# A change to a kernel

A Trainium2 kernel in raw Bass. Each change is traced through the code before it is run; then its result is given, and at the end why.

## The inputs

From the reference program:

~~~python
D_MODEL = 2048
BATCH = 1
SEQ = 256
DEPTH = 2
CHUNK = 64
Q_BLOCK = 128
HEAD_DIM = 128
N_HEADS = D_MODEL // HEAD_DIM
H_SB = N_HEADS // 3
H_FOX = N_HEADS // 3
H_DIFF = N_HEADS - H_SB - H_FOX
MIX_WIDTH = N_HEADS * HEAD_DIM
DIFF_HALF = HEAD_DIM // 2
N_IN = 3 * MIX_WIDTH + H_FOX
N_EXPERTS = 16
N_GROUPS = 4
EXPERTS_PER_GROUP = N_EXPERTS // N_GROUPS
TOP_K = 2
D_EXPERT = D_MODEL // 4
EPS = 1e-6
kernel_name = 'hybrid_diff_sb_fox_groupmoe_trunk'
_drawn_inputs = setup_inputs
def setup_inputs(seed: int = 0) -> dict:
    key = jax.random.key(seed)
    ks = jax.random.split(key, 24)
    f32 = jnp.float32
    nrm = lambda k, shape, sc: jax.random.normal(k, shape, f32) * sc
    gain = lambda k, shape: 1.0 + 0.02 * jax.random.normal(k, shape, f32)
    res_scale = (2.0 * DEPTH) ** -0.5
    return {
        'x': jax.random.normal(ks[0], (BATCH, SEQ, D_MODEL), f32),
        'attn_norm': gain(ks[1], (DEPTH, D_MODEL)),
        'w_in': nrm(ks[2], (DEPTH, D_MODEL, N_IN), D_MODEL ** -0.5),
        'b_forget': jax.random.uniform(ks[3], (DEPTH, H_FOX), f32, 1.0, 6.0),
        'qnorm_diff': gain(ks[4], (DEPTH, DIFF_HALF)),
        'knorm_diff': gain(ks[5], (DEPTH, DIFF_HALF)),
        'lam_q1': nrm(ks[6], (DEPTH, DIFF_HALF), 0.1),
        'lam_k1': nrm(ks[7], (DEPTH, DIFF_HALF), 0.1),
        'lam_q2': nrm(ks[8], (DEPTH, DIFF_HALF), 0.1),
        'lam_k2': nrm(ks[9], (DEPTH, DIFF_HALF), 0.1),
        'subln_diff': gain(ks[10], (DEPTH, HEAD_DIM)),
        'onorm_sb': gain(ks[11], (DEPTH, HEAD_DIM)),
        'qnorm_fox': gain(ks[12], (DEPTH, HEAD_DIM)),
        'knorm_fox': gain(ks[13], (DEPTH, HEAD_DIM)),
        'onorm_fox': gain(ks[14], (DEPTH, HEAD_DIM)),
        'w_out': nrm(ks[15], (DEPTH, MIX_WIDTH, D_MODEL), MIX_WIDTH ** -0.5 * res_scale),
        'ffn_norm': gain(ks[16], (DEPTH, D_MODEL)),
        'w_router': nrm(ks[17], (D_MODEL, N_EXPERTS), D_MODEL ** -0.5),
        'router_bias': nrm(ks[18], (N_EXPERTS,), 0.01),
        'w_gate': nrm(ks[19], (DEPTH, N_EXPERTS, D_MODEL, D_EXPERT), D_MODEL ** -0.5),
        'w_up': nrm(ks[20], (DEPTH, N_EXPERTS, D_MODEL, D_EXPERT), D_MODEL ** -0.5),
        'w_down': nrm(ks[21], (DEPTH, N_EXPERTS, D_EXPERT, D_MODEL), D_EXPERT ** -0.5 * res_scale),
    }
def setup_inputs(seed=0):
    import zlib
    import numpy as np
    out = dict(_drawn_inputs(seed))
    spreads = {}
    factors = {}
    for name, (base, spread) in spreads.items():
        noise = np.random.default_rng([zlib.crc32(name.encode()), seed]).standard_normal(out[name].shape)
        drawn = base * np.exp(spread * noise) if base else spread * noise
        out[name] = jnp.asarray(drawn.astype(out[name].dtype))
    for name, factor in factors.items():
        out[name] = (out[name] * factor).astype(out[name].dtype)
    return out
~~~

## The kernel

This version passes the check below. Parts that the changes do not touch are left out, as marked.

~~~python
from contextlib import ExitStack, contextmanager
import numpy as np
import concourse.bass as bass
from concourse import mybir
F32 = mybir.dt.float32
F32R = mybir.dt.float32r
I32 = mybir.dt.int32
U32 = mybir.dt.uint32
ALU = mybir.AluOpType
ACT = mybir.ActivationFunctionType
AX = mybir.AxisListType.X
P = 128
D, SEQ, DEPTH = 2048, 256, 2
NT = SEQ // P
NC = D // P
HD = 128
# ... lines 17 to 20 left out
FPAD = HC + 1
NE, NG, F = 16, 4, D // 4
EG = NE // NG
EPS = 1e-6
SLOTS = P // 2
STACK = 2 * SLOTS
BIG = 1e30
NOWHERE = 1048576.0
COLS = 512
UNIT = 4 * COLS
HALF = UNIT // 2
PART = 2 * D * F // (P * UNIT)
IN_UNITS = WIN * D // (P * UNIT)
OUT_UNITS = D * D // (P * UNIT)
EXP_UNITS = 3 * D * F // (P * UNIT)
NBLOCKS = (IN_UNITS + OUT_UNITS) // 4
# ... lines 37 to 44 left out
HEADS = [(g, i) for i in range(HA) for g in "abc" if i < {"a": HA, "b": HB, "c": HC}[g]]
QKV = {"a": (QA, KA, VA), "b": (QB, KB, VB), "c": (QC, KC, VC)}
MIX = {"a": 0, "b": HA, "c": HA + HB}
KIND = [g for g, _ in HEADS]
NORM_AT = [sum({"a": 4, "b": 0, "c": 2}[g] for g in KIND[:i]) for i in range(NH + 1)]
NORMS = NORM_AT[NH]
LATE = NH - 8
Q_AT = [3 * HD * i if i < LATE else 3 * HD * LATE + 2 * HD * (i - LATE) for i in range(NH)]
K_AT = [q + HD for q in Q_AT]
V_AT = [3 * HD * i + 2 * HD if i < LATE else 3 * HD * LATE + HD * (2 * (NH - LATE) + i - LATE) for i in range(NH)]
SPAN = P + SEQ
# ... lines 56 to 71 left out
IN_HALVES, OUT_HALVES = 2 * IN_UNITS, 2 * OUT_UNITS
HALVES = IN_HALVES + OUT_HALVES
# ... lines 74 to 79 left out
def steps_at(after, late=None):
    at = {}
# ... lines 82 to 102 left out
MIXED = {91: (0,), 92: (1,), 93: (2,), 94: (3,), 97: (4,), 98: (5,), 100: (6, 7)}
MIX_BANK = (0, 1, 0, 1, 2, 3, 2, 3)
# ... lines 105 to 112 stand in the diff
GATE_SIGMOID = {False: GATE_OUT[False] + 2, True: GATE_OUT[True] + 1}
GATE_SILU = {False: GATE_OUT[False] + 4, True: GATE_OUT[True] + 2}
# ... lines 115 to 118 left out
JOIN_BANK = (0, 6, 0, 2)
STORE = {PLAN[False].rindex("d") + DEEP_CUT - 3 * PART + k: n for n, k in enumerate((0, 1, 3, 5))}
def part_slot(h, first=False):
# ... lines 122 to 144 left out
    return t
FIXED = {
# ... lines 147 to 153 stand in the diff
    "qk_banked": (NH, 0), "qkT_ready": (NH, 0), "s_banked": (NH, 0), "z_ready": (HB, 0),
    "soft_ready": (HB, 0), "keep_ready": (HB, 0), "sum_ready": (HB, 0), "a_ready": (HB, 0),
    "aT_ready": (HB, 0), "neg_max": (HA + HC, 0), "exps_ready": (HA + HC, 0), "weights_ready": (HA, 0),
    "sums_ready": (HC, 0), "m_banked": (NH, 0), "wT_ready": (HA + HC, 0), "o_banked": (NH, 0),
# ... lines 158 to 164 stand in the diff
    def __init__(self, e, sems, start=None, counted=()):
        self.e, self.sems = e, sems
# ... lines 167 to 174 left out
    def due(self, k, n=1):
        e = self.e
        self.n[k] = self.n.get(k, 0) + n
        if k in self.reg:
            if k not in self.base:
                self.base[k] = e.snap(self.reg[k])
            value = self.base[k] + self.n[k]
        else:
            a, b = FIXED[k]
            value = self.start.get(k, 0) + self.n[k] + self.layer * a
            if b:
                if "rounds" not in self.base:
                    self.base["rounds"] = e.snap(self.rounds)
                value = value + self.base["rounds"] * b
        return value
    def fence(self):
        self.e.sem_inc(self.sems["fence"], 1)
    def by(self, k, n):
        return self.due(k, n - self.n.get(k, 0))
# ... lines 194 to 225 left out
        e.wait_ge(self.sems["again_ready"], self.due("again_ready"))
# ... lines 227 to 229 left out
            e.sem_inc(self.sems["again_read"], 1)
# ... lines 231 to 244 left out
def trunk(nc, x_in, in_units, forget_w, out_units, expert_units, norms, small_in, const_in, router_in,
          rows_dram, picks_dram, out):
    with ExitStack() as ctx:
# ... lines 248 to 251 left out
        bank = [ctx.enter_context(nc.psum_tensor(f"bank{i}", [P, COLS], F32)) for i in range(8)]
# ... lines 253 to 256 left out
        rows = sb("rows", [P, NT, D])
        wide = sb("wide", [P, D])
# ... lines 259 to 269 left out
        stat = sb("stat", [P, 3, NT, NORMS])
# ... lines 271 to 285 left out
        def table(at, width, form=None, **sizes):
# ... lines 287 to 291 left out
        info = table(352, 4 * NT * NE, "p (t n k) -> p t n k", t=NT, k=4)
        slots = table(480, 4 * NE, "p (n k) -> p n k", k=4)
# ... lines 294 to 300 left out
        ident, after, upto = cst("ident"), cst("after"), cst("upto")
        before, ones = cst("before"), cst("ones")
        strict = const[:, CN["before"][0]:CN["before2"][1]]
        score = wide[:, 0:4 * SPAN].rearrange("p (a b n) -> p a b n", a=2, b=2)
        chosen = wide[:, :].rearrange("p (t n s) -> p t n s", t=NT, n=NE)
        router_raw = rows[:, 0, 0:NC * NE].rearrange("p (c n) -> p c n", c=NC)
        spare = proj[:, :, :].rearrange("p t n -> p (t n)")
        ring = [raw[:, j, :] for j in range(RAW)] + [spare[:, j * UNIT:(j + 1) * UNIT] for j in range(DEEP - RAW)]
        gathered = [spare[0:SLOTS, (4 + b) * D:(5 + b) * D] for b in range(2)]
        picked = [spare[:, 4 * D:5 * D], spare[:, 5 * D:6 * D], rows[:, 1, :], wide[:, :]]
        last_rows = rows[SLOTS:STACK, 0, :]
        back = [table(192, P), table(852, P)]
# ... lines 313 to 318 stand in the diff
        weights = [wT[:, i % 2, :] if i < LATE
                   else proj[:, i % 2, (i - LATE) // 2 * SPAN:((i - LATE) // 2 + 1) * SPAN] for i in range(NH)]
        squares = wide[:, 4 * SPAN:4 * SPAN + NT * 2 * HD]
# ... lines 322 to 327 left out
        S = {n: sem(n) for n in (
            "start_landed const_landed x_landed out_stored router_ready hi_ready lo_ready cut_free block_out "
            "xt_banked xt_hi xt_lo gate_out gate_turned up_out up_turned sigmoid act_ready act_hi act_lo "
            "out_ready out_free proj_free "
            "act_done dve_done fence").split() + [k for k in FIXED if k not in ("cut_free", "block_out", "raw_landed5", "raw_landed7")]}
# ... lines 333 to 343 left out
        def _(e):
# ... lines 345 to 351 left out
            def load(units, at, slots=RAW, behind=RAW):
                for j in range(slots):
                    e.wait_ge(S["lo_ready"], t_.due("lo_ready", 2) + 2 * (DEEP - (behind if j < RAW else slots)))
# ... lines 355 to 447 left out
        def _(e):
            act_ = nc.scalar.activation
# ... lines 450 to 453 left out
            def cut(h, slots=RAW, first=0):
# ... lines 455 to 458 left out
                act_(wh[:, h % CUT, :], ring[j][:, h % 2 * HALF:(h % 2 + 1) * HALF], ACT.Copy)\
                    .then_inc(S["hi_ready"], 1)
            def part_cut(h, at, first=False):
# ... lines 462 to 465 left out
                act_(high[part_slot(h, first)], ring[j][:, h % 2 * HALF:(h % 2 + 1) * HALF], ACT.Copy)\
# ... lines 467 to 474 stand in the diff
                    last = act_(xh[:, c, :], bank[m][:, c % 2 * SEQ:(c % 2 + 1) * SEQ], ACT.Copy,
                                scale=gain(c))
                last.then_inc(S["t_hi"], 1)
            def layer_gain(k):
                return lambda c: gains[:, k, c:c + 1]
# ... lines 480 to 482 left out
            act_(rt[:, :, 0:NE], router_raw, ACT.Copy).then_inc(S["router_ready"], 1)
            e.wait_ge(S["router_ready"], 2)
            e.wait_ge(S["x_landed"], 16 * NT)
            for layer in t_.layers():
                e.wait_ge(S["gains_ready"], t_.due("gains_ready"))
                def query(i):
                    e.wait_ge(S["qk_banked"], t_.by("qk_banked", i + 1))
                    scale = {"a": (sml("gqa"), sml("gka")), "b": (float(HD) ** -0.5, 1.0),
                             "c": (sml("gqc"), sml("gkc"))}[KIND[i]]
                    for k in range(2):
                        last = act_(qkT[:, i % 2, k, :], turned_qk_bank[:, k * SEQ:(k + 1) * SEQ], ACT.Copy,
                                    scale=scale[k])
                    last.then_inc(S["qkT_ready"], 1)
                def stick_scores(i):
                    b = i % 2
                    e.wait_ge(S["s_banked"], t_.by("s_banked", i + 1))
                    if i >= 2:
                        e.wait_ge(S["m_banked"], t_.by("m_banked", i - 1))
                    act_(score[:, b, 1, :], score_bank[0][:, 0:SPAN], ACT.Abs).then_inc(S["act_done"], 1)
                    act_(score[:, b, 0, :], score_bank[0][:, 0:SPAN], ACT.Copy).then_inc(S["z_ready"], 1)
# ... lines 503 to 508 left out
                def exps(i):
                    b = i % 2
                    e.wait_ge(S["neg_max"], t_.due("neg_max"))
                    for k in range(2 if KIND[i] == "a" else 1):
                        for t, r in enumerate(ROWS):
                            c = 2 * t + k
                            last = act_(score[:, b, k, r], score[:, b, k, r], ACT.Exp,
                                        bias=soft[:, i % 3, 1, c:c + 1],
                                        accum_out=soft[:, i % 3, 2, c:c + 1])
# ... lines 518 to 527 left out
                def output(i):
# ... lines 529 to 531 left out
                    for t in range(NT):
                        scale = inv_sum[:, HEADS[i][1], t:t + 1] if KIND[i] == "c" else 1.0
# ... lines 534 to 538 left out
                def head_squares(j):
                    e.wait_ge(S["block_out"], t_.by("block_out", j + 1))
                    for i in NORMED[j]:
# ... lines 542 to 544 left out
                        for t in range(NT):
                            for k in range(parts):
                                at, n = Q_AT[i] + k * (2 * HD // parts), 2 * HD // parts
                                to = t * 2 * HD + k * n
                                last = act_(squares[:, to:to + n], proj[:, t, at:at + n], ACT.Square,
                                            accum_out=stat[:, 0, t, NORM_AT[i] + k:NORM_AT[i] + k + 1])
                        last.then_inc(S["sq_ready"], 1)
                def during(n):
                    if n in (5, 6):
                        if n == 5:
                            e.wait_ge(S["x_ready"], t_.due("x_ready", NT))
                        ins = square_rows(slice(0, D), 0, (n - 5,))
# ... lines 557 to 592 left out
                    if n == HALVES - 4:
                        e.wait_ge(S["block_out"], t_.by("block_out", NBLOCKS - 1))
                        square_rows(slice(0, D - COLS), 1)
                for g in range(NC // 2):
                    turned_hi(g, layer_gain(0), 4 + g % 4)
                    cut(g)
                    if g == 3:
                        e.wait_ge(S["small_landed"], t_.due("small_landed", 32))
                        act_(fc[:, :, 0:FPAD], fcr[:, :, :], ACT.Copy).then_inc(S["f_hi"], 1)
                for n in range(NC // 2 - LEAD, HALVES):
                    if n + LEAD < HALVES:
                        cut(n + LEAD)
                    during(n)
                e.wait_ge(S["block_out"], t_.by("block_out", NBLOCKS))
                e.wait_ge(S["x_ready"], t_.due("x_ready", NT))
                square_rows(slice(D - COLS, D), 0).then_inc(S["rows_squared"], 1)
                for g in range(6, 8):
# ... lines 610 to 615 stand in the diff
                         bank[m][:, :].rearrange("p (c n) -> p c n", n=SLOTS), ACT.Copy).then_inc(S["xt_hi"], 1)
                def gate_out():
                    act_(wide_act, bank[0][:, :], ACT.Copy).then_inc(S["gate_out"], 1)
                def gate_sigmoid():
                    e.wait_ge(S["gate_turned"], t_.due("gate_turned"))
                    act_(gate_act, bank[6][:, 0:4 * SLOTS], ACT.Sigmoid).then_inc(S["sigmoid"], 1)
                def up_out():
                    act_(wide_act, bank[1][:, :], ACT.Copy).then_inc(S["up_out"], 1)
                def act_hi(places=(STACK, 0)):
                    e.wait_ge(S["act_ready"], t_.due("act_ready"))
                    for at in places:
                        ins = act_(actT[:, :, at:at + SLOTS], act.rearrange("p (c n) -> p c n", n=SLOTS), ACT.Copy)
                    ins.then_inc(S["act_hi"], 1)
                def store(b, k, n):
                    if k == 0:
                        e.wait_ge(S["out_free"], t_.due("out_free"))
                    ins = act_(expert_out[b][:, k * COLS:(k + 1) * COLS], bank[2 + k][0:SLOTS, :], ACT.Copy,
                               scale=slots[0:SLOTS, bass.ds(n, 1), 2:3].rearrange("p a b -> p (a b)"))
                    if k == 3:
                        ins.then_inc(S["out_ready"], 1)
                def last_store(k):
                    if k == 0:
                        e.wait_ge(S["out_free"], t_.due("out_free"))
                    act_(last_rows[:, k * COLS:(k + 1) * COLS], bank[2 + k][SLOTS:STACK, :], ACT.Copy,
                         scale=last_weight[SLOTS:STACK, 2:3]).then_inc(S["last_out"], 1)
# ... lines 641 to 684 left out
        def _(e):
# ... lines 686 to 823 left out
            def down_half(h, j):
# ... lines 825 to 829 left out
                for c in range(2):
                    r = slice(c * COLS, (c + 1) * COLS)
                    o = bank[2 + 2 * (h % 2) + c][:, :]
                    mm(o, actT[:, k, 0:STACK], high[j][:, r], start=(k == 0), stop=False)
                    mm(o, actT[:, k, 0:STACK], low[j][:, r], start=False, stop=False)
# ... lines 835 to 845 stand in the diff
                    for t in range(NT):
                        mm(bank[4][:, 4 * NE:4 * NE + 4], pair[t], info[:, t, NE - 1, :], start=(t == 0),
                           stop=(t == NT - 1))
                    for t in range(NT):
                        last = e.transpose(bank[4][:, (1 + t) * P:(2 + t) * P], pair[t], ident)
                if experts[-1] in (FIRST - 1, NE - 1):
                    last.then_inc(S["slot_banked"], 1)
            def join():
                for j in range(4):
# ... lines 855 to 857 left out
                    for t in range(NT):
                        last = mm(bank[JOIN_BANK[j] + t][:, :], back[t],
                                  rows[:, 0, j * COLS:(j + 1) * COLS], start=True, stop=True)
                    last.then_inc(S["joined"], 1)
            def step(b, first=False, last=False):
                for h, part in enumerate(PLAN[first]):
                    n = PLAN[first][:h].count(part)
                    if part == "d":
# ... lines 866 to 873 stand in the diff
                        turn_act(0, "gate_out", "gate_turned")
                    if h in XT[first] and not last:
# ... lines 876 to 878 left out
            e.sem_inc(S["cut_free"], CUT)
            e.wait_ge(S["start_landed"], 32)
            e.wait_ge(S["router_ready"], 2)
            for layer in t_.layers():
# ... lines 883 to 921 left out
                for n in range(4, HALVES):
# ... lines 923 to 936 left out
                    for g in MIXED.get(n, ()):
                        at_least("mix_scaled", g + 1)
                        if g in (0, 4):
                            e.wait_ge(S["block_out"], t_.ahead("block_out", 1))
# ... lines 941 to 953 left out
                for t in range(NT):
                    for u in range(t + 1):
                        mm(bank[5][:, t * NE:(t + 1) * NE], before if u == t else ones, route[:, 7, u, :],
                           start=(u == 0), stop=(u == t))
                for t in range(NT):
                    last = mm(bank[5][:, NT * NE:(NT + 1) * NE], ones, route[:, 7, t, :],
                              start=(t == 0), stop=(t == NT - 1))
                last.then_inc(S["rank_banked"], 1)
                with t_.one_round():
# ... lines 963 to 968 stand in the diff
                    e.wait_ge(S["xt_lo"], t_.ahead("xt_lo", 1))
# ... lines 970 to 980 left out
        def _(e):
            v = nc.vector
            t_ = tally(e, start={"cut_free": CUT, "block_out": 2}, tells=False,
                       counted=("hi_ready", "xt_hi", "sigmoid", "act_hi", "up_turned", "dve_done"))
            def cut(h, slots=RAW, first=0):
                e.wait_ge(S["hi_ready"], t_.due("hi_ready"))
                v.tensor_tensor(wl[:, h % CUT, :],
                                ring[(first + h // 2) % slots][:, h % 2 * HALF:(h % 2 + 1) * HALF],
                                wh[:, h % CUT, :].bitcast(F32), ALU.subtract).then_inc(S["lo_ready"], 1)
            def part_cut(h, at, first=False):
                j = part_slot(h, first)
# ... lines 992 to 998 stand in the diff
                last.then_inc(S["dve_done"], 1)
                e.wait_ge(S["dve_done"], t_.due("dve_done"))
                v.tensor_scalar(y.bitcast(I32), ms.bitcast(I32), 1, None, ALU.arith_shift_right)\
                    .then_inc(S["dve_done"], 1)
                e.wait_ge(S["dve_done"], t_.due("dve_done"))
# ... lines 1004 to 1009 stand in the diff
                    e.wait_ge(S["dve_done"], t_.due("dve_done"))
                    v.tensor_tensor(r, r, ms, ALU.mult).then_inc(S["dve_done"], 1)
                    e.wait_ge(S["dve_done"], t_.due("dve_done"))
                    done = r if to is None else to
                    v.scalar_tensor_tensor(out=y if k < 2 else done, in0=r, scalar=1.5, in1=y, op0=ALU.add,
                                           op1=ALU.mult).then_inc(S["dve_done"], 1)
                    e.wait_ge(S["dve_done"], t_.due("dve_done"))
            def at_least(k, n):
                if n > t_.n.get(k, 0):
                    e.wait_ge(S[k], t_.by(k, n))
            def turned_lo(g, gain, m):
                e.wait_ge(S["t_hi"], t_.due("t_hi"))
                for c in (2 * g, 2 * g + 1):
                    last = v.scalar_tensor_tensor(out=xl[:, c, :],
                                                  in0=bank[m][:, c % 2 * SEQ:(c % 2 + 1) * SEQ],
                                                  scalar=gain(c), in1=xh[:, c, :].bitcast(F32),
                                                  op0=ALU.mult, op1=ALU.subtract)
                last.then_inc(S["t_lo"], 1)
            def layer_gain(k):
                return lambda c: gains[:, k, c:c + 1]
# ... lines 1030 to 1035 left out
            e.sem_inc(S["lo_ready"], 2 * DEEP)
# ... lines 1037 to 1042 left out
            e.sem_inc(S["block_out"], 2)
            e.sem_inc(S["x_ready"], NT)
            e.sem_inc(S["x_cols"], 4)
            e.sem_inc(S["again_read"], 4)
# ... lines 1047 to 1053 left out
            for layer in t_.layers():
                e.sem_inc(S["x_cols"], 4)
# ... lines 1056 to 1061 left out
                def scales():
# ... lines 1063 to 1067 left out
                    for k in range(2):
                        ins = v.tensor_tensor_reduce(out=scratch, in0=vec[:, 2 * k, :], in1=vec[:, 2 * k + 1, :],
                                                     scale=1.0, scalar=0.0, op0=ALU.mult, op1=ALU.add,
                                                     accum_out=lam[:, k:k + 1])
                        if k == 0:
                            ins.then_inc(S["dve_done"], 1)
                            e.wait_ge(S["dve_done"], t_.due("dve_done"))
                    ins.then_inc(S["lam_dots"], 1)
                def lam_all():
                    e.wait_ge(S["lam_exp"], t_.due("lam_exp"))
                    v.tensor_tensor(lam[:, 2:3], lam[:, 0:1], lam[:, 1:2], ALU.subtract).then_inc(S["dve_done"], 1)
# ... lines 1079 to 1081 left out
                def to_proj(j):
                    for t in range(NT):
                        last = v.tensor_scalar(proj[:, t, j * COLS:(j + 1) * COLS], bank[2 * (j % 2) + t][:, :],
                                               rx[:, t:t + 1], None, ALU.mult)
                    last.then_inc(S["block_out"], 1)
                def to_x(j):
                    for t in range(NT):
# ... lines 1089 to 1094 stand in the diff
                        e.wait_ge(S["block_out"], t_.by("block_out", j + 1))
                        e.sem_inc(S["qk_ready"], 1)
# ... lines 1097 to 1099 left out
                    scale = {64 if KIND[i] == "a" else HD: (NORM_AT[i], NORM_AT[i + 1]) for i in heads}
                    inverse_root(stat, a, b, scale)
                    for i in heads:
                        n = NORM_AT[i + 1] - NORM_AT[i]
                        for t in range(NT):
                            ins = scaled_heads(proj[:, t, Q_AT[i]:Q_AT[i] + 2 * HD],
                                               stat[:, 2, t, NORM_AT[i]:NORM_AT[i + 1]], n)
                    ins.then_inc(S["qk_ready"], 1)
                def forget():
                    e.wait_ge(S["f_banked"], t_.due("f_banked"))
                    e.wait_ge(S["const_landed"], 16)
                    for t in range(NT):
                        ins = v.scalar_tensor_tensor(out=logf[:, 0, t, :], in0=bank[4 + t][:, 0:HC],
                                                     scalar=rx[:, t:t + 1], in1=sml("bf"),
                                                     op0=ALU.mult, op1=ALU.add)
                    ins.then_inc(S["dve_done"], 1)
                    e.wait_ge(S["dve_done"], t_.due("dve_done"))
                    for t in range(NT):
                        ins = v.scalar_tensor_tensor(out=logf[:, 0, t, :], in0=bank[4 + t][:, FPAD:FPAD + HC],
                                                     scalar=rx[:, t:t + 1], in1=logf[:, 0, t, :],
                                                     op0=ALU.mult, op1=ALU.add)
                    ins.then_inc(S["dve_done"], 1)
# ... lines 1122 to 1137 left out
                    v.tensor_tensor(z, w, z, ALU.subtract).then_inc(S["dve_done"], 1)
# ... lines 1139 to 1149 left out
                def row_max(i):
# ... lines 1151 to 1163 left out
                    else:
# ... lines 1165 to 1168 left out
                        ins = v.scalar_tensor_tensor(out=s[:, 2 * P:SPAN], in0=lg[:, 2 * P:SPAN],
# ... lines 1170 to 1173 left out
                    for t, r in enumerate(ROWS):
                        ins = v.tensor_reduce(soft[:, m, 0, 2 * t:2 * t + ns], score[:, b, 0:ns, r], AX, ALU.max)
# ... lines 1176 to 1180 left out
                def weigh(i):
# ... lines 1182 to 1192 left out
                    for t, r in enumerate(ROWS):
                        ins = v.tensor_scalar(score[:, b, 1, r], score[:, b, 1, r],
                                              soft[:, m, 3, 2 * t + 1:2 * t + 2], None, ALU.mult)
                    ins.then_inc(S["dve_done"], 1)
                    e.wait_ge(S["dve_done"], t_.due("dve_done"))
                    for t, r in enumerate(ROWS):
                        ins = v.scalar_tensor_tensor(out=score[:, b, 0, r], in0=score[:, b, 0, r],
                                                     scalar=soft[:, m, 3, 2 * t:2 * t + 1],
                                                     in1=score[:, b, 1, r], op0=ALU.mult, op1=ALU.subtract)
                    ins.then_inc(S["weights_ready"], 1)
                def out_norms(first, end):
                    at_least("o_ready", 2 * end)
                    inverse_root(out_stat, 2 * first, 2 * end, {HD: (2 * first, 2 * end)})
                    for g in range(first, end):
                        k = slice(2 * g, 2 * g + 2)
                        for t in range(NT):
                            ins = scaled_heads(rows[:, t, 2 * g * HD:(2 * g + 2) * HD], out_stat[:, 2, t, k], 2)
                        ins.then_inc(S["mix_scaled"], 1)
                    if end == NH // 2:
                        e.sem_inc(S["gain_free"], 1)
                        e.sem_inc(S["proj_free"], 1)
                def during(n):
# ... lines 1215 to 1218 left out
                    if n == 7:
                        e.wait_ge(S["x_ready"], t_.due("x_ready", NT))
                        e.wait_ge(S["rows_squared"], t_.due("rows_squared"))
                        inverse_root(stat, 0, 1, {D: (0, 1)}, rx[:, :].unsqueeze(2))
                    if n == 8:
                        lam_all()
                    if n % 8 == 0 and 8 <= n <= IN_HALVES:
# ... lines 1226 to 1231 stand in the diff
                        forgotten()
                    for i in STICK.get(n, ()):
# ... lines 1234 to 1252 left out
                    if n > HALVES - 8 and n - HALVES + 7 < 6:
                        g = n - HALVES + 7
                        turned_lo(g, layer_gain(1), 4 + g % 4)
                for g in range(NC // 2):
                    turned_lo(g, layer_gain(0), 4 + g % 4)
                    cut(g)
                for n in range(NC // 2 - LEAD, HALVES):
                    if n + LEAD < HALVES:
                        cut(n + LEAD)
                    during(n)
                e.wait_ge(S["cut_free"], t_.due("cut_free", HALVES))
# ... lines 1264 to 1282 stand in the diff
                    return ap.unsqueeze(2).to_broadcast([P, ap.shape[1], n])
                e.wait_ge(S["r_banked"], t_.due("r_banked"))
                for t in range(NT):
                    ins = v.tensor_scalar(route[:, 0, t, :], bank[t][:, NE:2 * NE], stat[:, 2, t, 0:1], None,
                                          ALU.mult)
                ins.then_inc(S["dve_done"], 1)
                e.wait_ge(S["dve_done"], t_.due("dve_done"))
                for t in range(NT):
                    ins = v.scalar_tensor_tensor(out=route[:, 0, t, :], in0=bank[t][:, 0:NE],
# ... lines 1292 to 1298 stand in the diff
                v.reciprocal(R(0), R(0)).then_inc(S["dve_done"], 1)
                e.wait_ge(S["dve_done"], t_.due("dve_done"))
# ... lines 1301 to 1306 left out
                v.tensor_tensor(pairs[:, :, 5:6], m[:, :, 2:3], m[:, :, 3:4], ALU.add).then_inc(S["dve_done"], 1)
                e.wait_ge(S["dve_done"], t_.due("dve_done"))
                v.tensor_reduce(few[:, 0, :], pairs[:, :, :], AX, ALU.max).then_inc(S["dve_done"], 1)
                e.wait_ge(S["dve_done"], t_.due("dve_done"))
                by = lambda k: few[:, k, :].rearrange("p (t g) -> p t g", t=NT)
                v.tensor_reduce(few[:, 1, 0:NT], by(0), AX, ALU.max).then_inc(S["dve_done"], 1)
                e.wait_ge(S["dve_done"], t_.due("dve_done"))
                v.tensor_tensor(by(2), by(0), over(few[:, 1, 0:NT], NG), ALU.is_ge).then_inc(S["dve_done"], 1)
                e.wait_ge(S["dve_done"], t_.due("dve_done"))
                v.tensor_tensor(few[:, 2, :], few[:, 2, :], cst("gcode"), ALU.mult).then_inc(S["dve_done"], 1)
                e.wait_ge(S["dve_done"], t_.due("dve_done"))
                v.tensor_reduce(few[:, 3, 0:NT], by(2), AX, ALU.max).then_inc(S["dve_done"], 1)
                e.wait_ge(S["dve_done"], t_.due("dve_done"))
                v.tensor_tensor(by(2), by(2), over(few[:, 3, 0:NT], NG), ALU.is_equal).then_inc(S["dve_done"], 1)
                e.wait_ge(S["dve_done"], t_.due("dve_done"))
                v.tensor_scalar(few[:, 2, :], few[:, 2, :], BIG, -BIG, ALU.mult, ALU.add).then_inc(S["dve_done"], 1)
                e.wait_ge(S["dve_done"], t_.due("dve_done"))
                v.tensor_tensor(G(2), G(1), over(few[:, 2, :], EG), ALU.add).then_inc(S["dve_done"], 1)
                e.wait_ge(S["dve_done"], t_.due("dve_done"))
                ecode = cst("ecode").rearrange("p (t n) -> p t n", t=NT)
                for k in (4, 5):
                    v.tensor_reduce(few[:, 4, 0:NT], R(2), AX, ALU.max).then_inc(S["dve_done"], 1)
                    e.wait_ge(S["dve_done"], t_.due("dve_done"))
                    v.tensor_tensor(R(3), R(2), over(few[:, 4, 0:NT], NE), ALU.is_ge).then_inc(S["dve_done"], 1)
                    e.wait_ge(S["dve_done"], t_.due("dve_done"))
                    v.tensor_tensor(R(3), R(3), ecode, ALU.mult).then_inc(S["dve_done"], 1)
                    e.wait_ge(S["dve_done"], t_.due("dve_done"))
                    v.tensor_reduce(few[:, 5, 0:NT], R(3), AX, ALU.max).then_inc(S["dve_done"], 1)
                    e.wait_ge(S["dve_done"], t_.due("dve_done"))
                    v.tensor_tensor(R(k), R(3), over(few[:, 5, 0:NT], NE), ALU.is_equal).then_inc(S["dve_done"], 1)
                    e.wait_ge(S["dve_done"], t_.due("dve_done"))
                    if k == 4:
                        v.scalar_tensor_tensor(out=R(2), in0=R(4), scalar=-2.0 * BIG, in1=R(2),
# ... lines 1340 to 1346 stand in the diff
                v.tensor_reduce(few[:, 4, 0:NT], R(6), AX, ALU.add).then_inc(S["dve_done"], 1)
                e.wait_ge(S["dve_done"], t_.due("dve_done"))
# ... lines 1349 to 1351 left out
                v.tensor_copy(info[:, :, :, 0], token)
                v.scalar_tensor_tensor(out=info[:, :, :, 1], in0=R(5), scalar=float(SEQ), in1=token,
                                       op0=ALU.mult, op1=ALU.add)
                v.tensor_copy(info[:, :, :, 3], token)
# ... lines 1356 to 1360 left out
                v.scalar_tensor_tensor(out=R(3),
                                       in0=bank[5][:, 0:NT * NE].rearrange("p (t n) -> p t n", t=NT),
                                       scalar=1.0, in1=R(7), op0=ALU.add, op1=ALU.mult).then_inc(S["dve_done"], 1)
                e.wait_ge(S["dve_done"], t_.due("dve_done"))
                v.tensor_copy(left[:, :], bank[5][:, NT * NE:(NT + 1) * NE])
                v.tensor_scalar(R(3), R(3), -1.0, None, ALU.add).then_inc(S["dve_done"], 1)
# ... lines 1367 to 1372 left out
                def gate_silu():
                    e.wait_ge(S["sigmoid"], t_.due("sigmoid"))
                    v.tensor_tensor(gate_act, bank[6][:, 0:4 * SLOTS], gate_act, ALU.mult).then_inc(S["dve_done"], 1)
# ... lines 1376 to 1380 left out
                def act_lo(places=(SLOTS,), hi=0):
                    e.wait_ge(S["act_hi"], t_.due("act_hi"))
                    for at in places:
                        ins = v.tensor_tensor(actT[:, :, at:at + SLOTS], act.rearrange("p (c n) -> p c n", n=SLOTS),
                                              actT[:, :, hi:hi + SLOTS].bitcast(F32), ALU.subtract)
                    ins.then_inc(S["act_lo"], 1)
                def choose(a, b):
                    v.tensor_tensor(chosen[:, :, a:b, :],
                                    cst("slot").unsqueeze(1).unsqueeze(1).to_broadcast([P, NT, b - a, SLOTS]),
                                    route[:, 3, :, a:b].unsqueeze(3).to_broadcast([P, NT, b - a, SLOTS]),
                                    ALU.is_equal).then_inc(S["chosen_ready"], 1)
# ... lines 1392 to 1398 stand in the diff
                        .then_inc(S["dve_done"], 1)
                    e.wait_ge(S["dve_done"], t_.due("dve_done"))
                    if b == NE:
                        v.tensor_scalar(tok_at[s, LAST:NE, 0], slots[s, LAST:NE, 0], -1.0, 0.0, ALU.add, ALU.max)
                    for k, at in ((0, tok_at), (1, put_at)):
                        c = min(b, LAST)
                        ins = v.scalar_tensor_tensor(out=at[s, a:c, 0], in0=slots[s, a:c, k], scalar=-1.0,
                                                     in1=pick[s, 0, a:c], op0=ALU.add, op1=ALU.add)
                    ins.then_inc(S["tables_ready"], 1)
                    e.wait_ge(S["tables_ready"], t_.due("tables_ready"))
                def last_tables():
# ... lines 1410 to 1414 left out
                    v.scalar_tensor_tensor(out=inside, in0=place, scalar=0.0, in1=route[:, 4:6, :, :],
                                           op0=ALU.is_ge, op1=ALU.mult).then_inc(S["dve_done"], 1)
                    e.wait_ge(S["dve_done"], t_.due("dve_done"))
                    v.scalar_tensor_tensor(out=inside, in0=place, scalar=float(SLOTS), in1=inside,
                                           op0=ALU.is_lt, op1=ALU.mult).then_inc(S["dve_done"], 1)
# ... lines 1420 to 1423 left out
                def add_picks(k):
                    e.wait_ge(S[f"picks_landed{k}"], t_.due(f"picks_landed{k}", 16 * NT))
                    for t in range(NT):
                        v.scalar_tensor_tensor(out=x[:, t, :], in0=picked[NT * k + t],
                                               scalar=in_round[:, k, t:t + 1], in1=x[:, t, :],
                                               op0=ALU.mult, op1=ALU.add).then_inc(S["dve_done"], 1)
                def add_last(j):
                    e.wait_ge(S["joined"], t_.due("joined"))
                    c = slice(j * COLS, (j + 1) * COLS)
                    for t in range(NT):
                        ins = v.tensor_tensor(x[:, t, c], bank[JOIN_BANK[j] + t][:, :], x[:, t, c], ALU.add)
                    ins.then_inc(S["x_cols"], 1)
                def ask_again():
                    e.wait_ge(S["again_read"], t_.due("again_read", 4))
                    v.tensor_scalar(left[:, :], left[:, :], -float(SLOTS), None, ALU.add).then_inc(S["dve_done"], 1)
                    e.wait_ge(S["dve_done"], t_.due("dve_done"))
                    v.tensor_reduce(more[0:1, 0:1], left[0:1, :], AX, ALU.max).then_inc(S["dve_done"], 1)
                    e.wait_ge(S["dve_done"], t_.due("dve_done"))
                    v.tensor_scalar(again[0:1, 0:1], more[0:1, 0:1], 0.0, None, ALU.is_gt)\
                        .then_inc(S["again_ready"], 1)
                    v.tensor_scalar(R(3), R(3), -float(SLOTS), None, ALU.add).then_inc(S["dve_done"], 1)
                    e.wait_ge(S["dve_done"], t_.due("dve_done"))
                def step(b, first=False, last=False):
                    at = 0 if first or b == 1 else 4
                    for h in range(len(PLAN[first])):
                        part_cut(h, at, first)
# ... lines 1450 to 1456 stand in the diff
                            ask_again()
                        if h == UP_OUT + 1 and not first:
# ... lines 1459 to 1463 left out
                        if h in XT_MOVE[first] and not last:
# ... lines 1465 to 1471 stand in the diff
                        step(0)
# ... lines 1473 to 1486 left out
                    e.sem_inc(S["out_free"], NE - LAST)
                e.sem_inc(S["x_ready"], NT)
_INS = ("x", "in_units", "forget_w", "out_units", "expert_units", "norms", "small", "const", "router")
def kernel(x, attn_norm, w_in, b_forget, qnorm_diff, knorm_diff, lam_q1, lam_k1, lam_q2, lam_k2,
# ... lines 1491 to 1503 left out
        for k, at in enumerate((Q_AT[i], K_AT[i], V_AT[i])):
# ... lines 1505 to 1507 left out
    experts = [gate[:, 0], up[:, 0]]
# ... lines 1509 to 1513 left out
    experts = np.concatenate(experts + [down[:, NE - 1]], 1)
# ... lines 1515 to 1547 left out
~~~

## The check

Each version is built for the chip and then run in the instruction-level simulator with its race detector on. The run must end, and the outputs must be finite and agree with the reference within bounds. A version can fail by a data race, a semaphore race, a deadlock, NaN or inf, wrong values, a read of memory that it has not written, or a refusal by the build. The simulator fills memory that was never written with NaN and refuses most reads of bytes that still belong to an earlier tile. The race detector takes semaphore waits and drains, with what follows from them, as order. Queue order serves between TensorE's matmuls and transposes, except in the row-tile case below; on another engine it does not order a compute instruction's write after an earlier compute instruction's read, whatever the distance. It also counts as data races, when nothing orders them, two engines on one PSUM bank and 32-partition quadrant, reads included; two matmuls from different row tiles of one tiling mode into one bank and quadrant; and two Pool instructions in which different Q7 cores both read or both write the same 16 partitions, the cores being counted from each operand's start partition. A wait on an engine's compute instruction covers its earlier compute instructions. Most reads of SBUF or PSUM bytes last written under another tensor's name are refused, padding included.

## Change 1, to the kernel above

~~~diff
--- before.py
+++ after.py
@@ -105,8 +105,8 @@
 XT = {False: {PART + 3: 0, 2 * PART: 1}, True: {2: 0, PART: 1}}
 XT_MOVE = {f: {h + DEEP_CUT + 1: g for h, g in at.items()} for f, at in XT.items()}
 FIRST = 2
-LISTED = {h: tuple(range(FIRST + 4 * i, min(NE, FIRST + 4 * i + 4))) for i, h in enumerate((1, 2, 3, 4))}
-TABLES = 9
+TABLES = 12
+EARLY = 6
 PLAN = {True: "g" * PART + "u" * PART, False: "gggguuggddggdduudduudduu", None: "d" * PART}
 GATED_AT = {first: PLAN[first].rindex("g") for first in (False, True)}
 GATE_OUT = {first: at + DEEP_CUT for first, at in GATED_AT.items()}
@@ -147,7 +147,7 @@
     "gain_landed": (16, 0), "small_landed": (32, 0), "rows_stored": (16 * NT, 0),
     "raw_landed5": (0, 2 * NE * EXP_UNITS), "raw_landed7": (0, 2 * NE * EXP_UNITS), "picks_filled": (32, 0), "picks_landed0": (0, 16 * NT), "picks_landed1": (0, 16 * NT), "last_out": (0, 4),
     "joined": (0, 4), "x_ready": (2 * NT, 0), "x_cols": (4, 4), "sq_ready": (HA + HC, 0), "gains_ready": (1, 0), "rows_squared": (2, 0),
-    "rows_ready": (NT, 0), "gain_free": (1, 0), "t_banked": (3 * NC // 2, 0), "t_hi": (3 * NC // 2, 0),
+    "rows_ready": (NT, 0), "rows_gained": (1, 0), "root_ready": (1, 0), "gain_free": (1, 0), "t_banked": (3 * NC // 2, 0), "t_hi": (3 * NC // 2, 0),
     "t_lo": (3 * NC // 2, 0), "qk_ready": (IN_UNITS // 4 - 1, 0), "f_hi": (1, 0), "f_lo": (1, 0), "f_banked": (1, 0), "f_ready": (1, 0),
     "f_log": (1, 0), "logf_ready": (1, 0), "lam_dots": (1, 0), "lam_exp": (1, 0), "d_banked": (1, 0),
     "d_ready": (1, 0), "d_turned": (1, 0), "dT_ready": (1, 0),
@@ -158,7 +158,7 @@
     "o_ready": (NH, 0), "mix_scaled": (NH // 2, 0), "r_banked": (1, 0), "r_summed": (1, 0),
     "r_exp": (1, 0), "mask_ready": (1, 0),
     "rank_banked": (1, 0), "block_out": (NBLOCKS, 0), "cut_free": (2 * (IN_UNITS + OUT_UNITS), 2 * NE * EXP_UNITS + DEEP_CUT - CUT),
-    "again_ready": (0, 1), "again_read": (0, 4), "chosen_ready": (0, 2), "slot_banked": (0, 2),
+    "again_ready": (0, 1), "again_read": (0, 4), "chosen_ready": (0, 3), "slot_banked": (0, 2),
     "tables_ready": (0, 2),
 }
 class Tally:
@@ -313,6 +313,7 @@
         spare_cut = xl[:, :, :].rearrange("p (k c) n -> p k (c n)", k=4)
         high = [wh[:, j, :] for j in range(CUT)] + [spare_cut[:, j, :] for j in range(2)]
         low = [wl[:, j, :] for j in range(CUT)] + [spare_cut[:, 2 + j, :] for j in range(2)]
+        squared = [spare[:, (4 + t) * D:(5 + t) * D] for t in range(NT)]
         expert_out = [rows[0:SLOTS, b, :] for b in range(2)]
         stacked = [xh[:, b * (NC // 2):(b + 1) * (NC // 2), :].rearrange("p c (k n) -> p (c k) n", n=STACK)
                    for b in range(2)]
@@ -467,8 +468,10 @@
                     .then_inc(S["hi_ready"], 1)
             def square_rows(cols, at, tiles=range(NT)):
                 for t in tiles:
-                    ins = act_(rows[:, t, cols], x[:, t, cols], ACT.Square, accum_out=stat[:, 0, t, at:at + 1])
+                    ins = act_(squared[t][:, cols], x[:, t, cols], ACT.Square, accum_out=stat[:, 0, t, at:at + 1])
                 return ins
+            def normal_rows(t):
+                act_(rows[:, t, :], rows[:, t, :], ACT.Copy, scale=stat[:, 2, t, 0:1]).then_inc(S["rows_ready"], 1)
             def turned_hi(g, gain, m):
                 e.wait_ge(S["t_banked"], t_.due("t_banked"))
                 for c in (2 * g, 2 * g + 1):
@@ -610,6 +613,10 @@
                     turned_hi(g, layer_gain(1), 4 + g % 4)
                 e.wait_ge(S["r_summed"], t_.due("r_summed"))
                 act_(route[:, 0, :, :], route[:, 0, :, :], ACT.Exp, scale=-1.0).then_inc(S["r_exp"], 1)
+                e.wait_ge(S["root_ready"], t_.due("root_ready"))
+                e.wait_ge(S["rows_gained"], t_.due("rows_gained"))
+                for t in range(NT):
+                    normal_rows(t)
                 def rows_hi(b, g, m=7):
                     e.wait_ge(S["xt_banked"], t_.due("xt_banked"))
                     act_(stacked[b][:, 8 * g:8 * g + 8, 0:SLOTS],
@@ -835,11 +842,11 @@
                     last = mm(o, actT[:, k, SLOTS:SLOTS + STACK], high[j][:, r], start=False, stop=(k == 3))
                 last.then_inc(S["cut_free"], 1)
             def list_slots(experts):
-                if experts[0] in (0, FIRST):
+                if experts[0] in (0, FIRST, EARLY):
                     e.wait_ge(S["chosen_ready"], t_.due("chosen_ready"))
                 for k in experts:
                     for t in range(NT):
-                        last = mm(bank[4][0:SLOTS, 4 * k:4 * k + 4], chosen[:, t, k, :], info[:, t, k, :],
+                        last = mm(bank[2 if k < FIRST else 4][0:SLOTS, 4 * k:4 * k + 4], chosen[:, t, k, :], info[:, t, k, :],
                                   start=(t == 0), stop=(t == NT - 1))
                 if experts[-1] == NE - 1:
                     pair = [chosen[:, t, LAST:NE, :].rearrange("p n s -> p (n s)") for t in range(NT)]
@@ -866,8 +873,6 @@
                         down_half(n, part_slot(h, first))
                     else:
                         up_half(b, "gu".index(part), n, part_slot(h, first))
-                    if first and h in LISTED:
-                        list_slots(LISTED[h])
                     if h == UP_TURN and not first:
                         turn_act(4 * SLOTS, "up_out", "up_turned")
                     if h == GATE_TURN[first]:
@@ -963,6 +968,8 @@
                     e.sem_inc(S["cut_free"], DEEP_CUT - CUT)
                     e.wait_ge(S["out_ready"], t_.ahead("out_ready", 1))
                     list_slots(range(FIRST))
+                    list_slots(range(FIRST, EARLY))
+                    list_slots(range(EARLY, NE))
                     for g in range(2):
                         turn_gathered(0, g, (7, 5)[g])
                     e.wait_ge(S["xt_lo"], t_.due("xt_lo"))
@@ -992,7 +999,7 @@
                 e.wait_ge(S["hi_ready"], t_.due("hi_ready"))
                 v.tensor_tensor(low[j], ring[(at + h // 2) % DEEP][:, h % 2 * HALF:(h % 2 + 1) * HALF],
                                 high[j].bitcast(F32), ALU.subtract).then_inc(S["lo_ready"], 1)
-            def inverse_root(st, a, b, scale, to=None):
+            def inverse_root(st, a, b, scale, to=None, seeded=None):
                 ms, y, r = st[:, 0, :, a:b], st[:, 1, :, a:b], st[:, 2, :, a:b]
                 for k, (c, d) in scale.items():
                     last = v.tensor_scalar(st[:, 0, :, c:d], st[:, 0, :, c:d], 1.0 / k, EPS, ALU.mult, ALU.add)
@@ -1004,6 +1011,8 @@
                 v.tensor_scalar(y.bitcast(I32), y.bitcast(I32), -1.0, 1597463007.0, ALU.mult, ALU.add)\
                     .then_inc(S["dve_done"], 1)
                 e.wait_ge(S["dve_done"], t_.due("dve_done"))
+                if seeded:
+                    seeded()
                 for k in range(3):
                     v.scalar_tensor_tensor(out=r, in0=y, scalar=-0.5, in1=y, op0=ALU.mult, op1=ALU.mult)\
                         .then_inc(S["dve_done"], 1)
@@ -1089,6 +1098,11 @@
                         c = slice(j * COLS, (j + 1) * COLS)
                         last = v.tensor_tensor(x[:, t, c], bank[2 * (j % 2) + t][:, :], x[:, t, c], ALU.add)
                     last.then_inc(S["block_out"], 1)
+                def gain_rows(j):
+                    c = slice(j * COLS, (j + 1) * COLS)
+                    for t in range(NT):
+                        ins = v.tensor_tensor(rows[:, t, c], x[:, t, c], wide[:, c], ALU.mult)
+                    return ins
                 def head_norms(j):
                     heads = NORMED[j]
                     if not heads:
@@ -1226,6 +1240,11 @@
                         to_proj(n // 8 - 1)
                     if n % 8 == 0 and n > IN_HALVES:
                         to_x((n - IN_HALVES) // 8 - 1)
+                    if n == HALVES - 6:
+                        e.wait_ge(S["gain_landed"], t_.due("gain_landed", 16))
+                    if HALVES - 6 <= n < HALVES - 3:
+                        e.wait_ge(S["block_out"], t_.by("block_out", NBLOCKS - 1))
+                        gain_rows(n - HALVES + 6)
                     if n == 16:
                         forget()
                     if n == 18:
@@ -1264,19 +1283,17 @@
                 to_x(OUT_UNITS // 4 - 1)
                 e.wait_ge(S["block_out"], t_.by("block_out", NBLOCKS))
                 e.sem_inc(S["x_ready"], NT)
+                gain_rows(OUT_UNITS // 4 - 1).then_inc(S["rows_gained"], 1)
                 e.wait_ge(S["rows_squared"], t_.due("rows_squared"))
                 v.tensor_tensor(stat[:, 0, :, 0:1], stat[:, 0, :, 0:1], stat[:, 0, :, 1:2], ALU.add)\
                     .then_inc(S["dve_done"], 1)
                 e.wait_ge(S["dve_done"], t_.due("dve_done"))
-                inverse_root(stat, 0, 1, {D: (0, 1)})
-                for g in range(6, 8):
-                    turned_lo(g, layer_gain(1), 4 + g % 4)
+                def last_low_parts():
+                    for g in range(6, 8):
+                        turned_lo(g, layer_gain(1), 4 + g % 4)
+                inverse_root(stat, 0, 1, {D: (0, 1)}, seeded=last_low_parts)
+                e.sem_inc(S["root_ready"], 1)
                 e.wait_ge(S["x_ready"], t_.due("x_ready", NT))
-                e.wait_ge(S["gain_landed"], t_.due("gain_landed", 16))
-                def normal_rows(t):
-                    v.scalar_tensor_tensor(out=rows[:, t, :], in0=x[:, t, :], scalar=stat[:, 2, t, 0:1],
-                                           in1=wide[:, :], op0=ALU.mult, op1=ALU.mult)\
-                        .then_inc(S["rows_ready"], 1)
                 R = lambda k: route[:, k, :, :]
                 G = lambda k: route[:, k, :, :].rearrange("p t (g n) -> p (t g) n", n=EG)
                 def over(ap, n):
@@ -1292,7 +1309,6 @@
                                                  scalar=stat[:, 2, t, 0:1], in1=route[:, 0, t, :],
                                                  op0=ALU.mult, op1=ALU.add)
                 ins.then_inc(S["r_summed"], 1)
-                normal_rows(0)
                 e.wait_ge(S["r_exp"], t_.due("r_exp"))
                 v.tensor_scalar(R(0), R(0), 1.0, None, ALU.add).then_inc(S["dve_done"], 1)
                 e.wait_ge(S["dve_done"], t_.due("dve_done"))
@@ -1340,7 +1356,6 @@
                                                op0=ALU.mult, op1=ALU.add).then_inc(S["dve_done"], 1)
                         e.wait_ge(S["dve_done"], t_.due("dve_done"))
                 v.tensor_tensor(R(7), R(4), R(5), ALU.add).then_inc(S["mask_ready"], 1)
-                normal_rows(1)
                 e.wait_ge(S["mask_ready"], t_.due("mask_ready"))
                 v.tensor_tensor(R(6), R(0), R(7), ALU.mult).then_inc(S["dve_done"], 1)
                 e.wait_ge(S["dve_done"], t_.due("dve_done"))
@@ -1392,7 +1407,7 @@
                 def tables(a, b):
                     e.wait_ge(S["slot_banked"], t_.due("slot_banked"))
                     s = slice(0, SLOTS)
-                    v.tensor_copy(slots[s, a:b, :], bank[4][s, 4 * a:4 * b].rearrange("p (n k) -> p n k", k=4))\
+                    v.tensor_copy(slots[s, a:b, :], bank[2 if b <= FIRST else 4][s, 4 * a:4 * b].rearrange("p (n k) -> p n k", k=4))\
                         .then_inc(S["dve_done"], 1)
                     e.wait_ge(S["dve_done"], t_.due("dve_done"))
                     v.tensor_scalar(pick[s, 0, a:b], slots[s, a:b, 0], 0.0, NOWHERE, ALU.is_equal, ALU.mult)\
@@ -1450,7 +1465,6 @@
                         if h == DEEP_CUT - 1 and first:
                             for g in range(2):
                                 rows_lo(0, g, (7, 5)[g])
-                            choose(FIRST, NE)
                         if h == TABLES and first:
                             tables(FIRST, NE)
                             last_tables()
@@ -1465,7 +1479,9 @@
                             rows_lo(1 - b, XT_MOVE[first][h])
                 with t_.one_round():
                     choose(0, FIRST)
+                    choose(FIRST, EARLY)
                     tables(0, FIRST)
+                    choose(EARLY, NE)
                     step(0, first=True)
                     with t_.loop(e.Fori(0, NE // 2 - 1)):
                         step(1)
~~~

### Trace

1. Hunks in order.
- Constants: `LISTED` goes, `TABLES` 9→12, `EARLY = 6`.
- `FIXED`: `rows_gained`, `root_ready` added at (1,0); `chosen_ready` 2→3 per round.
- `squared`: two D-wide views of `proj` at `spare` 4D and 5D.
- ACT: squares write to `squared`; `normal_rows` moves to ACT, after `r_exp`.
- PE: three `list_slots` calls before `turn_gathered`; experts 0,1 in bank 2, the rest in bank 4.
- DVE: `inverse_root` takes `seeded`; `gain_rows` at n=122..124 and after the last `to_x`; `root_ready`; `normal_rows` removed; `tables(0,2)` reads bank 2; chooses become 0:2, 2:6, 6:16.

2. Sizes. IN_UNITS = 6144·2048/262144 = 48 and OUT_UNITS = 16, so IN_HALVES=96, HALVES=128, NBLOCKS=16. As `picked` uses `spare` up to 6D=12288, `proj` rows are 6144 wide. `squared[0]` is `proj[:,1,2048:4096]` and `squared[1]` is `proj[:,1,4096:6144]`. PART=8, and `PLAN[True]` has 16 entries, so h=12 occurs.

3. Do the squares at n=5,6 destroy live `proj` data? `to_proj(j)` runs at n=8(j+1), so columns from 2048 are first written at n=40. DVE waits `rows_squared` at n=7, which orders its writes after ACT's. In layer 1 the earlier users are the picks read by `add_picks` and the gathered tiles. ACT waits `x_ready`, incremented at the layer end by DVE; x cannot be final before those reads. Closed by `e.wait_ge(S["x_ready"], t_.due("x_ready", NT))`.

4. And at n=124? The late `weights` views use columns up to 4·384=1536 of each tile, below 2048. V columns are read by PE for the heads, and `MIXED` ends at n=100. ACT waits `block_out` at 15: 12 `to_proj` plus `to_x(0..2)` at n=104, 112, 120. Those output blocks depend on every mixed head, hence on all V reads. Deep ring slots in `spare` must lie below 4D, because `gathered` already occupies 4D and 5D during expert rounds. A later gather writes `gathered[0]`: it follows DVE's `tables_ready`, and DVE waited the final `rows_squared`. Disjoint or ordered in each case.

5. `gain_rows` at 122, 123, 124 reads x columns 0:512, 512:1024, 1024:1536, written by `to_x(0..2)`. Its wait `t_.by("block_out", NBLOCKS - 1)` asks for 15 after the start of 2, reached by `to_x(2)` at n=120, so DVE waits only for its own earlier writes and does not hang on itself. Repeating `by` adds 0. Columns 1536:2048 follow the wait on NBLOCKS. The writes to `rows` come after PE's transposes of the mix, through the banks that `to_x` reads. ACT's squares, formerly in `rows`, no longer collide with these writes.

6. Can the moved `gain_landed` wait hang? The gain load needs `gain_free`, incremented by DVE when `out_norms` ends at NH//2, needed before the out blocks at n=104. The issuing queue is left out; nothing printed puts that load behind an event later than n=122. The total stays 16 per layer with one wait.

7. `seeded=last_low_parts` runs after a `dve_done` wait and before the Newton loop. It needs `t_hi` from ACT for g=6,7. ACT reaches these after its final squares, PE after `x_ready`, and DVE incremented that earlier. No cycle. The `y` and `ms` values are not touched by `turned_lo`.

8. `e.sem_inc(S["root_ready"], 1)` is a sequencer increment, which by the Trainium skill's PSUM page does not signal completion of earlier engine work. Is the root finished? The loop's last operation increments `dve_done` and a wait follows it inside `inverse_root`; the increment comes after that wait. `rows_gained` hangs on the last multiply and covers the earlier ones. ACT waits for both before reading `stat[:,2,t,0:1]` and `rows`.

9. ACT then scales `rows` in place, incrementing `rows_ready` once per tile, NT=2 per layer as in `FIXED`. DVE no longer increments it. ACT first needs `r_summed`, which DVE gives before waiting `r_exp`; `r_exp` is incremented before the row work. DVE therefore proceeds. A [P,1] fp32 scale on an SBUF-to-SBUF Copy is legal. x·gain·root only changes the rounding order.

10. `wide` is read by `gain_rows` and overwritten by `choose`, a write after a read on one engine. The `dve_done` increments and waits in the root and routing code stand between. In later rounds `wide` is `picked[3]`; `choose(0, FIRST)` already needed that read finished, and the two further chooses follow it.

11. Counts per round: three chooses; PE waits for experts[0] = 0, 2, 6, also three. `slot_banked` rises for last expert 1 and 15, two, matching `tables(0,2)` and `tables(2,16)`. PE can finish list 0:2 after the first choose; DVE does choose 2:6, then waits `slot_banked`. Choose 6:16 follows and releases PE's third list. No cycle: none of this needs `turn_gathered`.

12. Bank 2 is the new PSUM use. Earlier readers include ACT's `store` (k=0), closed by the `out_ready` wait; DVE's last `to_x` and `add_last(3)` on banks 2,3, closed by `chosen_ready`, a later DVE instruction; and `last_store` on partitions 64:128, which is in other quadrants and precedes the join. DVE reads bank 2 columns 0:8 on partitions 0:64, exactly those written, while PE may write bank 4: a different bank. Without the split this would have been a collision.

13. When is bank 2 or 4 overwritten next? The first step has only g and u parts (banks 0, 1) with turns in 6, 7, 5. Down parts start in the next step and need low parts that DVE makes after h=12. `tables(2,16)` reads bank 4 columns 8:64, all written by k=2..15. The reads inside `last_tables` are partly left out; they still precede later DVE cuts and waits.

14. Does delaying tables to 12 break `R(3)`? The line after `last_tables()` in the same branch is `ask_again()`, so the subtraction of SLOTS still follows all three chooses and the tables. Experts 0 and 1 are covered by `tables(0,2)`, so their gathers do not need h=12. Expert 2's gather is turned only in the next step.

15. Forecast: no fault is established. The riskiest new access is PE's list in bank 2 against DVE's reads of it, closed by `chosen_ready` before and by the `slot_banked` wait after; next is the square scratch in `proj`, closed by `block_out` and `rows_squared`. The remaining doubt is in hidden queue code around `gain_landed` and `rows_ready`. A pass is expected.

Verdict before the run: it passes the check (chance of passing: 81 in 100).

### Result

The version passed the check. It also gave the right result on a Trainium2 chip.

## Why change 1 passed

A near version failed with a data race:

~~~text
PsumBankConflict: PSUM bank conflict (core 0): DVE READ(bank4) and the earlier PE WRITE(bank4) both use PSUM bank 4, partitions 0-31, and nothing orders them: the earlier instruction is PE instruction #2001 and engine DVE is only synchronized with PE instructions through #1993.
Prior Instruction I-8683 :  PE Matmult out=[dt.float32@bank4_set+20:[[512, 64], [1, 4]]] in=[dt.float32@qkT_set+436:[[1024, 128], [1, 4]], dt.float32@wide_set+1344:[[2048, 128], [1, 64]]] start_tensor_calc=False stop_tensor_calc=True tile_size=(128, 64) tile_position=(0, 0) 
[cut]
~~~

From that version to this one:

~~~diff
--- before.py
+++ after.py
@@ -847,5 +847,5 @@
                 for k in experts:
                     for t in range(NT):
-                        last = mm(bank[4][0:SLOTS, 4 * k:4 * k + 4], chosen[:, t, k, :], info[:, t, k, :],
+                        last = mm(bank[2 if k < FIRST else 4][0:SLOTS, 4 * k:4 * k + 4], chosen[:, t, k, :], info[:, t, k, :],
                                   start=(t == 0), stop=(t == NT - 1))
                 if experts[-1] == NE - 1:
@@ -1408,5 +1408,5 @@
                     e.wait_ge(S["slot_banked"], t_.due("slot_banked"))
                     s = slice(0, SLOTS)
-                    v.tensor_copy(slots[s, a:b, :], bank[4][s, 4 * a:4 * b].rearrange("p (n k) -> p n k", k=4))\
+                    v.tensor_copy(slots[s, a:b, :], bank[2 if b <= FIRST else 4][s, 4 * a:4 * b].rearrange("p (n k) -> p n k", k=4))\
                         .then_inc(S["dve_done"], 1)
                     e.wait_ge(S["dve_done"], t_.due("dve_done"))
~~~

The tightest place is the early slot listing. DVE issues `choose(0, FIRST)`, `choose(FIRST, EARLY)`, then `tables(0, FIRST)`. PE needs only the second `chosen_ready` to begin experts 2 to 5, so those matmuls can run while DVE copies the table of experts 0 and 1. The `slot_banked` wait in `tables` covers only PE's first list.

`bank[2 if k < FIRST else 4]` and `bank[2 if b <= FIRST else 4]` put the first list and its read in bank 2, leaving the concurrent writes in bank 4.

The near version kept both in bank 4. Its message fits: output `bank4_set+20` gives 4k = 20, so k = 5; `wide_set+1344` is 1024 + 5·64, so t = 1, n = 5. That is the last matmul of `list_slots(range(FIRST, EARLY))`. PE #2001 against a synchronized #1993 leaves eight instructions, four experts times two tiles. The DVE read is not printed; likely it is the copy in `tables(0, FIRST)`.

Disjoint columns do not help: the stated check and the Trainium skill's PSUM page both count bank and 32-partition quadrant. Reuse of bank 2 after DVE's earlier reads is closed by `chosen_ready`, and after ACT's stores by the `out_ready` wait.

The trace in hindsight. The forecast was right. Step 12 decided it, with step 11: PE may run list 2:6 during DVE's first table read, and "Without the split this would have been a collision" is what the near run shows. Step 2 took IN_UNITS = 48 from a width that is left out. Step 4's ring bound ("must lie below 4D"), step 6's issue of the gain load, step 7's PE order, step 13's `last_tables` reads and step 14's expert 2 gather also rested on left-out lines. The pass settles that none of these breaks the checked run, including the open doubt over `gain_landed` and `rows_ready`; the chip run gave the right result separately.

To carry over. When a listing is split so that TensorE may go on while VectorE reads the first part, compare what each wait covers with bank and quadrant, not columns, and check that the early read's bank differs from the one still being written.
